# A change to a kernel

A Trainium2 kernel in Tile for eight cores. Each change is traced through the code before it is run; then its result is given, and at the end why.

## The inputs

From the reference program:

~~~python
D_MODEL = 1024
BATCH = 1
SEQ = 256
DEPTH = 1
DEC_BATCH = 1
DEC_SEQ = 1024
PAST_LEN = 128
N_ATT_HEADS = 16
N_KV_GROUPS = 4
ATT_HEAD_DIM = D_MODEL // N_ATT_HEADS
ATT_WIDTH = N_ATT_HEADS * ATT_HEAD_DIM
KV_WIDTH = N_KV_GROUPS * ATT_HEAD_DIM
WINDOW = 128
BLOCK = 128
N_MLSTM_HEADS = 4
MLSTM_WIDTH = D_MODEL
MLSTM_HEAD_DIM = MLSTM_WIDTH // N_MLSTM_HEADS
CHUNK = 128
FORGET_BIAS = 3.0
D_FF = 2816
CONV_WIDTH = 3
EPS = 1e-6
SPLIT_SIZES = (ATT_WIDTH, KV_WIDTH, KV_WIDTH,
               MLSTM_WIDTH, MLSTM_WIDTH, MLSTM_WIDTH, MLSTM_WIDTH,
               2 * N_MLSTM_HEADS, 2 * N_MLSTM_HEADS, 2 * D_MODEL)
IN_WIDTH = int(sum(SPLIT_SIZES))
SPLIT_POINTS = tuple(int(c) for c in np.cumsum(SPLIT_SIZES)[:-1])
kernel_name = "hybrid_bidir_mlstm_swa_encoder"
F32 = jnp.float32
_drawn_inputs = setup_float32
def setup_float32(seed: int = 0) -> dict:
    key = jax.random.key(0)
    ks = jax.random.split(key, 20)
    nrm = lambda k, shape, s: jax.random.normal(k, shape, F32) * s
    gain = lambda k, n: 1.0 + nrm(k, (DEPTH, n), 0.05)
    return {
        "x_prompt": nrm(ks[0], (BATCH, SEQ, D_MODEL), 1.0),
        "x_sample": nrm(ks[1], (DEC_BATCH, DEC_SEQ, D_MODEL), 1.0),
        "pre_mix_norm": gain(ks[2], D_MODEL),
        "w_in": nrm(ks[3], (DEPTH, D_MODEL, IN_WIDTH), D_MODEL ** -0.5),
        "b_in": nrm(ks[4], (DEPTH, IN_WIDTH), 0.02),
        "attn_sink": nrm(ks[5], (DEPTH, N_ATT_HEADS), 0.5),
        "mlstm_norm": gain(ks[6], MLSTM_WIDTH),
        "w_att_branch": nrm(ks[7], (DEPTH, ATT_WIDTH, D_MODEL), ATT_WIDTH ** -0.5),
        "w_mlstm_branch": nrm(ks[8], (DEPTH, MLSTM_WIDTH, D_MODEL), MLSTM_WIDTH ** -0.5),
        "w_out": nrm(ks[9], (DEPTH, D_MODEL, D_MODEL), D_MODEL ** -0.5),
        "post_mix_norm": gain(ks[10], D_MODEL),
        "pre_ffn_norm": gain(ks[11], D_MODEL),
        "w_ffn_up": nrm(ks[12], (DEPTH, D_MODEL, 2 * D_FF), D_MODEL ** -0.5),
        "ffn_conv_w": nrm(ks[13], (DEPTH, CONV_WIDTH, D_FF), CONV_WIDTH ** -0.5),
        "ffn_conv_b": nrm(ks[14], (DEPTH, D_FF), 0.02),
        "w_ffn_down": nrm(ks[15], (DEPTH, D_FF, D_MODEL), D_FF ** -0.5),
        "post_ffn_norm": gain(ks[16], D_MODEL),
    }
def setup_float32(seed=0):
    import zlib
    import numpy as np
    out = dict(_drawn_inputs(seed))
    spreads = {}
    factors = {'attn_sink': 7.523, 'ffn_conv_b': 4.97}
    for name, (base, spread) in spreads.items():
        noise = np.random.default_rng([zlib.crc32(name.encode()), seed]).standard_normal(out[name].shape)
        drawn = base * np.exp(spread * noise) if base else spread * noise
        out[name] = __import__('jax').numpy.asarray(drawn.astype(out[name].dtype))
    for name, factor in factors.items():
        out[name] = (out[name] * factor).astype(out[name].dtype)
    return out
def setup_inputs():
    return {k: jnp.asarray(v).astype(jnp.bfloat16) for k, v in setup_float32(0).items()}
~~~

## The kernel

This version passes the check below. Parts that the changes do not touch are left out, as marked.

~~~python
import numpy as np
import ml_dtypes
import concourse.bass as bass
from concourse import mybir
from concourse.replica_groups import get_cc_xor_peer_info, get_hbm_peer
BF = mybir.dt.bfloat16
F32 = mybir.dt.float32
ACTF = mybir.ActivationFunctionType
ALU = mybir.AluOpType
AX = mybir.AxisListType
EPS = 1e-6
BIG = 1e30
D, FF = 1024, 2816
O_AQ, O_AK, O_AV, O_MQ, O_MK, O_MV, O_MO, O_IF, O_G = 0, 1024, 1280, 1536, 2560, 3584, 4608, 5632, 5648
def input_shard_spec():
    return {}
def _consts():
    p = np.arange(128)
    eye = np.eye(128)
    ij = np.concatenate([eye, eye[:, ::-1]], axis=1).astype(ml_dtypes.bfloat16)
    dist = np.full((128, 4, 128), BIG)
    q, k = p[:, None], p[None, :]
# ... lines 23 to 44 left out
def kernel(tc, ins, outs):
# ... lines 46 to 51 left out
    W = {k: ins[k] for k in ins}
# ... lines 53 to 59 left out
    with ExitStack() as es:
        pool = es.enter_context(tc.sbuf_pool(name="pool", bufs=1))
        wk = es.enter_context(tc.sbuf_pool(name="wk", bufs=2))
        ring1 = es.enter_context(tc.sbuf_pool(name="ring1", bufs=5))
        esP, esA, esM = ExitStack(), ExitStack(), ExitStack()
        ps = esP.enter_context(tc.psum_pool(name="ps", bufs=1))
        pa = esA.enter_context(tc.sbuf_pool(name="pa", bufs=1, reuse_waits="tile"))
        def T(shape, dt=BF, name=None):
            return pool.tile(shape, dt, name=name)
        def TA(shape, dt=BF, name=None):
            return pa.tile(shape, dt, name=name)
        def pmm():
            return ps.tile([128, 512], F32, name="mm", tag="mm", bufs=2)
        def psc():
            return ps.tile([128, 512], F32, name="sc", tag="sc", bufs=2)
        def ptr():
            return ps.tile([128, 1024], BF, name="tr", tag="tr", bufs=2)
        def pacc():
            return ps.tile([128, 512], F32, name="acc", tag="acc", bufs=2)
        def mm(out, pairs):
            n = len(pairs)
            for i, (l, r) in enumerate(pairs):
                nc.tensor.matmul(out, lhsT=l, rhs=r, start=(i == 0), stop=(i == n - 1))
        def wch(ring=None):
            return (ring or ring1).tile([128, 8, 1024], BF, name="wch", tag="wch")
# ... lines 85 to 87 left out
        r_g = T([128, 16], F32, "r_g")
        yrA = T([128, 8, 168], BF, "yrA")
        yrM = T([128, 8, 168], BF, "yrM")
        def wslice(off, mul, n):
            return w_in[:, bass.ds(off + b * mul, n)].rearrange("(k p) c -> p k c", p=128)
        def kp(ap):
            return ap.rearrange("(k p) c -> p k c", p=128)
# ... lines 95 to 142 left out
        S = pid
# ... lines 144 to 178 left out
        def rms_rows(x, np_, col, out, act_sqrt=True):
            junk = wk.tile([128, 1024], BF, name="junk", tag="junk", bufs=1)
            nc.scalar.activation(junk[0:np_, :], x, ACTF.Square, accum_out=ss[0:np_, col:col + 1])
            st = wk.tile([128, 2], F32, name="st", tag="st")
            if act_sqrt:
                nc.scalar.activation(st[0:np_, 0:1], ss[0:np_, col:col + 1], ACTF.Sqrt, scale=1.0 / D, bias=epsc[0:np_, :])
                nc.vector.reciprocal(st[0:np_, 1:2], st[0:np_, 0:1])
            else:
                nc.gpsimd.tensor_scalar(st[0:np_, 0:1], ss[0:np_, col:col + 1], 1.0 / D, EPS, op0=ALU.mult, op1=ALU.add)
                nc.gpsimd.tensor_tensor(st[0:np_, 1:2], st[0:np_, 0:1], half_c[0:np_, :], op=ALU.pow)
            nc.vector.scalar_tensor_tensor(out, x, st[0:np_, 1:2], wbc[0:np_, :], op0=ALU.mult, op1=ALU.mult)
        def warm_pe(n, c=512):
            pd = pmm()
            for _ in range(n):
                nc.tensor.matmul(pd[:, 0:c], lhsT=zer[:, 0:128], rhs=zer[:, 0:c], start=True, stop=True)
        hs, sts = {}, {}
        def t_sq(i):
            x = xt[i]
            st = sts[i] = wk.tile([128, 4], F32, name="st", tag="st")
            junk = wk.tile([128, 1024], BF, name="junk", tag="junk", bufs=1)
            if i == 0:
                nc.scalar.activation(junk[:, 0:512], x[:, 0:512], ACTF.Square, accum_out=st[:, 2:3])
                nc.vector.tensor_tensor_reduce(out=junk[:, 512:1024], in0=x[:, 512:1024], in1=x[:, 512:1024], scale=1.0, scalar=0.0,
                                               op0=ALU.mult, op1=ALU.add, accum_out=st[:, 3:4])
                nc.vector.tensor_tensor(ss[:, 0:1], st[:, 2:3], st[:, 3:4], op=ALU.add)
            else:
                nc.scalar.activation(junk[:], x, ACTF.Square, accum_out=ss[:, i:i + 1])
            nc.scalar.activation(st[:, 0:1], ss[:, i:i + 1], ACTF.Sqrt, scale=1.0 / D, bias=epsc[:])
        def t_xw(i, eng):
            if i in (2, 3):
                hs[i] = (ysM, ysA)[i - 2][:].rearrange("p s c -> p (s c)")[:, 0:1024]
            else:
                hs[i] = wk.tile([128, 1024], BF, name="h", tag="h")[:]
            eng.tensor_tensor(hs[i], xt[i], wbc[:], op=ALU.mult)
        def t_h(i):
            st, h = sts[i], hs[i]
            nc.vector.reciprocal(st[:, 1:2], st[:, 0:1])
            pts = []
            for z in range(2):
                zs = slice(z * 512, z * 512 + 512)
                nc.vector.tensor_scalar(h[:, zs], h[:, zs], st[:, 1:2], None, op0=ALU.mult)
                pt = ptr()
                for k in range(4 * z, 4 * z + 4):
                    nc.tensor.transpose(pt[:, (k % 4) * 128:(k % 4 + 1) * 128], h[:, k * 128:(k + 1) * 128], perm[:])
                pts.append(pt[:, 0:512].rearrange("p (k t) -> p k t", k=4))
            hs[i] = pts
        def t_ev(i):
            nc.scalar.copy(hT[:, 0:4, i * 128:(i + 1) * 128], hs[i][0])
            nc.vector.tensor_copy(hT[:, 4:8, i * 128:(i + 1) * 128], hs[i][1])
        pgv = {}
        def t_mv(i):
            pg = pgv[i] = pmm()
            mm(pg[:, 0:256], [(hT[:, k, i * 128:(i + 1) * 128], wA[:, k, 0:256]) for k in range(8)])
        def t_mve(i):
            nc.vector.tensor_tensor(v[:, i, 0:256], pgv[i][:, 0:256], bbc[:, 0:256], op=ALU.add)
        def t_ai(i):
            pg = pgv[10 + i] = psc()
            mm(pg[:, 0:80], [(hT[:, k, i * 128:(i + 1) * 128], wA[:, k, 256:336]) for k in range(8)])
        def t_aie(i):
            pg = pgv[10 + i]
            nc.vector.tensor_tensor(av[:, i, :], pg[:, 0:64], bbc[:, 256:320], op=ALU.add)
            nc.vector.tensor_tensor(gall[:, i, :], pg[:, 64:80], bbc[:, 320:336], op=ALU.add)
        def proj1(dst, w, c, scale, bc, c0, dve=False):
            pg = pmm()
            mm(pg[:, 0:320], [(w[:, k, c:c + 128], hT[:, k, c0:c0 + 320]) for k in range(8)])
            if dve:
                nc.vector.tensor_scalar(dst[:, c0:c0 + 320], pg[:, 0:320], scale, bcol[:, bc:bc + 1], op0=ALU.mult, op1=ALU.add)
            else:
                nc.scalar.activation(dst[:, c0:c0 + 320], pg[:, 0:320], ACTF.Identity, bias=bcol[:, bc:bc + 1], scale=scale)
# ... lines 248 to 253 left out
        def per_core_cols():
            pt = ptr()
            nc.tensor.transpose(pt[:, 0:9], prow[0:9, :], I_b[0:9, 0:9])
            nc.vector.tensor_scalar(bcol[:, 0:2], pt[:, 0:2], -0.125, None, op0=ALU.mult)
            nc.vector.tensor_copy(bcol[:, 2:4], pt[:, 2:4])
            nc.vector.tensor_scalar(bcol[:, 4:6], pt[:, 4:6], 0.0625, None, op0=ALU.mult)
            nc.vector.tensor_copy(bcol[:, 6:7], pt[:, 6:7])
            nc.vector.tensor_scalar(bcol[:, 7:9], pt[:, 7:9], 16.0, None, op0=ALU.mult)
            nc.gpsimd.tensor_copy(wA[:, :, 400:464], wA[:, :, 336:400])
        def p_ak(c0):
            pg = pmm()
            mm(pg[:, 0:320], [(wA[:, k, 336:464], hT[:, k, c0:c0 + 320]) for k in range(8)])
            for z in range(2):
                zp = slice(z * 64, z * 64 + 64)
                if c0:
                    nc.vector.tensor_scalar(akZ[zp, z, c0:c0 + 320], pg[zp, 0:320], bcol[zp, 6:7], None, op0=ALU.add)
                else:
                    nc.scalar.activation(akZ[zp, z, c0:c0 + 320], pg[zp, 0:320], ACTF.Identity, bias=bcol[zp, 6:7])
        def p_aq(j, c0):
            proj1(aqT[:, j, :], wA, 464 + 128 * j, -0.125, j, c0, c0 > 0)
# ... lines 274 to 290 left out
        def g0():
            for c, e in enumerate((a * 4 + b, (1 - a) * 4 + b, a * 4 + b + 8, (1 - a) * 4 + b + 8)):
                nc.vector.tensor_copy(gsel[:, c, :].unsqueeze(2), gall[:, :, bass.ds(e, 1)])
            nc.vector.tensor_scalar(fx[:, 0, :], gsel[:, 2:4, :].rearrange("p c i -> p (c i)"), 3.0, None, op0=ALU.add)
            nc.scalar.activation(fx[:, 1, :], fx[:, 0, :], ACTF.Abs)
            nc.scalar.activation(fx[:, 2, :], fx[:, 1, :], ACTF.Exp, scale=-1.0)
            nc.scalar.activation(fx[:, 3, :], fx[:, 2, :], ACTF.Ln, bias=1.0)
            nc.vector.scalar_tensor_tensor(lf[:], fx[:, 0, :], 0.0, fx[:, 3, :], op0=ALU.min, op1=ALU.subtract)
            nc.scalar.activation(fx[:, 2, 0:1], fx[:, 3, 0:1], ACTF.Exp)
        E_ = mybir.EngineType
# ... lines 301 to 310 left out
            t_sq(2)
            t_mv(0)
            t_ev(1)
            t_xw(3, nc.vector)
            t_xw(4, nc.gpsimd)
            t_h(2)
            t_mve(0)
            t_sq(3)
            t_mv(1)
            t_ev(2)
            t_h(3)
            t_mve(1)
            t_sq(4)
            t_mv(2)
            t_ai(0)
            t_ev(3)
            t_ai(1)
            t_h(4)
            t_aie(0)
            t_mve(2)
            t_aie(1)
            t_mv(3)
            t_ev(4)
            t_ai(2)
            per_core_cols()
            p_ak(0)
            t_mve(3)
            t_aie(2)
        p_aq(0, 0)
        t_mv(4)
        t_mve(4)
        p_aq(1, 0)
        for i in (3, 4):
            t_ai(i)
            t_aie(i)
        g0()
        p_ak(320)
        nc.gpsimd.memset(ysA[:], 0.0)
        nc.gpsimd.memset(ysM[:], 0.0)
        nsink = T([128, 4], F32, "nsink")
        nc.gpsimd.tensor_scalar(nsink[:], sink16[:], -1.0, None, op0=ALU.mult)
        Dh = TA([128, 4, 512], F32, "Dh")
        for r in range(4):
            nc.gpsimd.tensor_scalar(Dh[:, r, :], dist, tab[:, r:r + 1], None, op0=ALU.mult)
        cf = TA([128, 384], F32, "cf")
        nc.gpsimd.tensor_copy(cf[:, 0:256], cb[:, 512:768])
        nc.gpsimd.tensor_copy(cf[:, 256:384], ij[:, 128:256])
        nc.gpsimd.tensor_copy(I_f32[:], ij[:, 0:128])
        triU, triD, J_f = cf[:, 0:128], cf[:, 128:256], cf[:, 256:384]
        I_f = I_f32[:]
        s_att = TA([128, 640], BF, "s_att")
        s4 = s_att[:, 0:512].rearrange("p (z c) -> p z c", z=2)
        nc.gpsimd.tensor_copy(s4[:, :, 0:128], akZ[:, :, 0:128])
        nc.gpsimd.tensor_copy(s4[:, :, 128:256], akZ[:, :, 512:640])
        nc.gpsimd.tensor_copy(s_att[:, 512:576], av[:, 0, :])
        nc.gpsimd.tensor_copy(s_att[:, 576:640], av[:, 4, :])
        oR = [None, None]
        esC = ExitStack()
        cc = esC.enter_context(tc.collective(
            replica_groups=G8,
            shared_outs=[r_att[:], r_k[:], r_v[:], r_g[:], yrA[:], yrM[:]],
            sems=6))
        def pair_send(sem, sends):
            for arm in tc.SwitchCoreId([mybir.EngineType.Pool], n=128):
                pr = get_hbm_peer(arm.pa)
                to = dict(pid=pr.peer_pid, routing_id=pr.peer_routing_id, dma_engine_mask=pr.peer_dma_mask)
                for dst, src in sends:
                    cc.remote_dma(dst, src, remote_sem=cc.sems[sem], **to)
            cc.wait_inc(cc.sems[sem], 16 * len(sends), acquire=[d for d, _ in sends])
        p_aq(0, 320)
        p_aq(1, 320)
        def chunk(src3, ring=None):
            t = wch(ring)
            nc.sync.dma_start(out=t[:], in_=src3)
            return t
        wg = [chunk(kp(w_in[:, O_G + 1024 * j:O_G + 1024 * (j + 1)])) for j in range(2)]
        gt = T([128, 16, 168], BF, "gt")
        xTo = T([128, 8, 168], BF, "xTo")
        hTo = T([128, 8, 168], BF, "hTo")
        pcol = T([128, 128], F32, "pcol")
        pcb = T([128, 8], BF, "pcb")
        bgh = T([128, 16], F32, "bgh")
        mA = T([128, 8, 168], BF, "mA")
        def f_mo(i):
            pg = pmm()
            mm(pg[:, 0:256], [(hT[:, k, i * 128:(i + 1) * 128], wA[:, k, 720:976]) for k in range(8)] + [(oneb8[:], bbc[:, 336:592])])
            th = wk.tile([128, 256], F32, name="oth", tag="oth")
            nc.scalar.activation(th[:], pg[:, 0:256], ACTF.Tanh, scale=0.5)
            nc.gpsimd.tensor_scalar(og[:, i, :], th[:], 0.5, 0.5, op0=ALU.mult, op1=ALU.add)
        def f_own(h):
            idm = I_b[0:84, 0:84] if h == 0 else J_b[0:84, 44:128]
            hh = wk.tile([128, 1024], BF, name="hh", tag="h")
            rms_rows(xo[h][0:84, :], 84, 5 + h, hh[0:84, :], act_sqrt=False)
            for src, dst in ((xo[h], xTo), (hh, hTo)):
                pt = ptr()
                for k in range(8):
                    nc.tensor.transpose(pt[:, k * 84:(k + 1) * 84], src[0:84, k * 128:(k + 1) * 128], idm)
                nc.vector.tensor_copy(dst[:, :, h * 84:(h + 1) * 84], pt[:, 0:672].rearrange("p (k t) -> p k t", k=8))
            for c in (h * 84, h * 84 + 18):
                nc.gpsimd.tensor_scalar(xTo[:, :, c:c + 1], xTo[:, :, c:c + 1], mL, None, op0=ALU.mult)
        def f_pst():
            pt = ptr()
            nc.tensor.transpose(pt[:, 0:128], pst, I_b)
            nc.vector.tensor_copy(pcol[:], pt[:, 0:128])
            nc.gpsimd.tensor_copy(pcb[:], pcol[:, 24:32])
            nc.gpsimd.tensor_scalar(bgh[:], pcol[:, 0:16], 0.5, None, op0=ALU.mult)
        def f_gate(m):
            pg = pmm()
            w = wg[m // 8]
            mm(pg[:, 0:168], [(w[:, k, (m % 8) * 128:(m % 8 + 1) * 128], hTo[:, k, :]) for k in range(8)])
            th = wk.tile([128, 168], BF, name="gth", tag="gth")
            nc.scalar.activation(th[:], pg[:, 0:168], ACTF.Tanh, scale=0.5, bias=bgh[:, m:m + 1])
            nc.gpsimd.tensor_scalar(gt[:, m, :], th[:], 0.5, 0.5, op0=ALU.mult, op1=ALU.add)
        def ymov(yr, kt, h0, h1):
            bb, j = kt // 2, kt % 2
            return yr[:, 2 * bb + h0:2 * bb + h1, j * 84:(j + 1) * 84]
        def f_wa(m):
            pg = pmm()
            mm(pg[:, 0:168].rearrange("p (a c) -> p a c", a=2), [(wts['wa'][:, k, m * 128:(m + 1) * 128], ymov(yrA, k, 0, 2)) for k in range(8)])
            nc.vector.tensor_tensor(mA[:, m, :], pg[:, 0:168], gt[:, m, :], op=ALU.mult)
        def g1():
            pg = pacc()
            nc.tensor.matmul(pg[:, 0:5], lhsT=triU, rhs=lf[:, 0:5], start=True, stop=True)
            nc.tensor.matmul(pg[:, 5:10], lhsT=triD, rhs=lf[:, 5:10], start=True, stop=True)
            nc.tensor.matmul(pg[:, 16:26], lhsT=ones_f[:], rhs=lf[:], start=True, stop=True)
            nc.vector.tensor_copy(tot[:], pg[:, 16:26])
            nc.vector.memset(pre[:], 0.0)
            for i in (2, 3, 4):
                nc.gpsimd.tensor_tensor(pre[:, i:i + 1], pre[:, i - 1:i], tot[:, i - 1:i], op=ALU.add)
            for i in (3, 2, 1):
                nc.vector.tensor_tensor(pre[:, 5 + i:6 + i], pre[:, 6 + i:7 + i], tot[:, 6 + i:7 + i], op=ALU.add)
            nc.vector.tensor_tensor(Bc[:], pg[:, 0:10], pre[:], op=ALU.add)
            nc.vector.tensor_tensor(u[:], gsel[:, 0:2, :].rearrange("p c i -> p (c i)"), Bc[:], op=ALU.subtract)
        def g2():
            pu = pacc()
            nc.tensor.transpose(pu[0:5, 0:128], u[:, 0:5], I_f)
            nc.tensor.transpose(pu[0:5, 128:256], u[:, 5:10], J_f)
            nc.vector.tensor_copy(ur[0:5, :], pu[0:5, 0:256])
            for d in range(2):
                nc.vector.tensor_tensor_scan(scn[0:5, d * 128:(d + 1) * 128], ur[0:5, d * 128:(d + 1) * 128], ur[0:5, d * 128:(d + 1) * 128],
                                             -BIG, op0=ALU.max, op1=ALU.max)
                nc.vector.tensor_scalar(dg[0:5, d * 5:d * 5 + 5], I_f[0:5, 0:5], scn[0:5, d * 128 + 127:d * 128 + 128], None, op0=ALU.mult)
            nc.vector.tensor_copy(scd[:, ::-1], scn[:, 128:256])
        def g3():
            pb = pacc()
            nc.tensor.matmul(pb[:, 0:10], lhsT=ones_f[:], rhs=dg[:], start=True, stop=True)
            nc.tensor.matmul(pb[:, 10:15], lhsT=scn[:, 0:128], rhs=I_b[:, 0:5], start=True, stop=True)
            nc.tensor.matmul(pb[:, 15:20], lhsT=scd[:], rhs=I_b[:, 0:5], start=True, stop=True)
            nc.vector.tensor_copy(bm[:], pb[:, 0:20])
            nc.vector.memset(cu[:], 0.0)
            nc.vector.memset(sg[:], 0.0)
            for i in (2, 3, 4):
                nc.vector.tensor_tensor(cu[:, i:i + 1], cu[:, i - 1:i], bm[:, i - 1:i], op=ALU.max)
            nc.gpsimd.tensor_copy(sg[:, 0:5], u[:, 0:5])
            nc.gpsimd.tensor_copy(sg[:, 5:6], tot[:, 0:1])
            nc.gpsimd.tensor_tensor(sg[:, 6:7], pre[:, 4:5], tot[:, 4:5], op=ALU.add)
            nc.vector.tensor_tensor(sg[:, 7:8], cu[:, 0:1], bm[:, 0:1], op=ALU.max)
            nc.vector.tensor_tensor(sg[:, 8:9], cu[:, 4:5], bm[:, 4:5], op=ALU.max)
        def f_kx():
            pair_send(1, [(r_k[:], kT[:].rearrange("p j t -> p (j t)")), (r_v[:], v[:].rearrange("p i e -> p (i e)"))])
        def f_gx():
            pair_send(2, [(r_g[:], sg[:])])
        pair_send(0, [(r_att[:], s_att[:])])
        fillers = []
        F = fillers.append
        def fk(j, c0):
            return lambda: proj1(kT[:, j, :], wB, 128 * j, 0.0625, 4 + j, c0, j == 0)
        def fq(j, c0):
            return lambda: proj1(mqT[:, j, :], wB, 256 + 128 * j, 1.0, 2 + j, c0)
        F(fk(0, 0)); F(g1); F(fk(0, 320)); F(fk(1, 0)); F(g2); F(fk(1, 320)); F(f_kx)
        F(fq(0, 0)); F(g3); F(f_gx); F(fq(0, 320)); F(fq(1, 0)); F(fq(1, 320))
        F(f_pst)
        F(lambda: f_own(0))
        F(lambda: f_own(1))
        wts = {}
        F(lambda: wts.update(wa=chunk(kp(W["w_att_branch"][0]))))
        for i in range(5):
            F(lambda i=i: f_mo(i))
        F(lambda: wts.update(wm=chunk(kp(W["w_mlstm_branch"][0])), wo=chunk(kp(W["w_out"][0]))))
        for m in range(16):
            F(lambda m=m: f_gate(m))
        def fill(n):
            for _ in range(n):
                if fillers:
                    fillers.pop(0)()
        pm = esM.enter_context(tc.sbuf_pool(name="pm", bufs=2, reuse_waits="tile"))
        def pm1(shape, dt=BF, name=None):
            return pm.tile(shape, dt, name=name, bufs=1)
        def kb(i0, i1):
            return lambda z: akZ[:, z, i0 * 128:i1 * 128]
        def rk_att(c):
            return lambda z: r_att[:, z * 256 + c:z * 256 + c + 128]
        def avs(i0, i1):
            return [av[:, i, :] for i in range(i0, i1)]
        def segs_of(i):
            if i == 0:
                return [(kb(0, 1), avs(0, 1), 1, 2), (rk_att(0), [r_att[:, 512:576]], 3, 4)]
            if i == 1:
                return [(kb(1, 3), avs(1, 3), 1, 3)]
            if i < 4:
                return [(kb(i - 1, i + 2), avs(i - 1, i + 2), 0, 3)]
            return [(kb(3, 5), avs(3, 5), 0, 2), (rk_att(128), [r_att[:, 576:640]], 3, 4)]
        def to_send(ys, yo, i, scale):
            pt = ptr()
            for j in range(2):
                nc.tensor.transpose(pt[:, j * 128:(j + 1) * 128], yo[:, j * 128:(j + 1) * 128], I_b)
            to_send_evac(ys, pt, i, scale)
        def to_send_evac(ys, pt, i, scale, split=False):
            if split:
                s0 = 2 * (i - 1)
                dst = ys[:, s0:s0 + 2, :].rearrange("p s (j c) -> p j s c", j=2)[:, :, :, 19:83]
                src = pt[:, 0:256].rearrange("p (j s t) -> p j s t", j=2, s=2)
                nc.vector.tensor_tensor(dst, src, scale.unsqueeze(2).unsqueeze(3).to_broadcast([128, 2, 2, 64]), op=ALU.mult)
            for j in range(0 if split else 2):
                if i == 0:
                    dst = ys[:, :, j * 84 + 1:j * 84 + 17]
                    src = pt[:, j * 128:(j + 1) * 128].rearrange("p (s t) -> p s t", s=8)
                else:
                    s0 = 2 * (i - 1)
                    dst = ys[:, s0:s0 + 2, j * 84 + 19:j * 84 + 83]
                    src = pt[:, j * 128:(j + 1) * 128].rearrange("p (s t) -> p s t", s=2)
                if scale is None:
                    nc.vector.tensor_copy(dst, src)
                else:
                    nc.scalar.activation(dst, src, ACTF.Copy, scale=scale[:, j:j + 1])
            y4 = ys[:].rearrange("p s (j c) -> p s j c", j=2)
            if i == 0:
                nc.gpsimd.tensor_copy(y4[:, 1:8, :, 0:1], y4[:, 0:7, :, 16:17])
                nc.gpsimd.tensor_copy(y4[:, 0:7, :, 17:18], y4[:, 1:8, :, 1:2])
            else:
                s0 = 2 * (i - 1)
                e = min(s0 + 2, 7)
                eng = nc.vector if split else nc.gpsimd
                eng.tensor_copy(y4[:, s0 + 1:e + 1, :, 18:19], y4[:, s0:e, :, 82:83])
                f0 = max(s0 - 1, 0)
                eng.tensor_copy(y4[:, f0:s0 + 1, :, 83:84], y4[:, f0 + 1:s0 + 2, :, 19:20])
        blk = {}
        def at_s(p):
            i, rp = order[p // 2], p % 2
            if rp == 0:
                blk[i] = dict(nm=pm.tile([128, 4], F32, name="anm", tag="anm", bufs=3), sm=pm.tile([128, 16], F32, name="asm", tag="asm", bufs=3))
            B = blk[i]
            B[rp] = pm.tile([128, 2, 384], BF, name="P", tag="P", bufs=3)
            for rr in range(2):
                r = 2 * rp + rr
                pS = psc()
                sS = pm.tile([128, 384], F32, name="sS", tag="sS", bufs=3)
                c = 0
                for ks, vl, d0, d1 in segs_of(i):
                    n = len(vl) * 128
                    nc.tensor.matmul(pS[:, c:c + n], lhsT=aqT[:, rp, i * 128:(i + 1) * 128], rhs=ks(rr), start=True, stop=True)
                    c += n
                c = 0
                sg_ = segs_of(i)
                for z, (ks, vl, d0, d1) in enumerate(sg_):
                    n = len(vl) * 128
                    init = nsink[:, r:r + 1] if z == 0 else B["sm"][:, 12 + r:13 + r]
                    acc = B["nm"][:, r:r + 1] if z == len(sg_) - 1 else B["sm"][:, 12 + r:13 + r]
                    nc.vector.tensor_tensor_reduce(out=sS[:, c:c + n], in0=pS[:, c:c + n], in1=Dh[:, r, d0 * 128:d1 * 128],
                                                   scale=1.0, scalar=init, op0=ALU.add, op1=ALU.min, accum_out=acc)
                    c += n
                nc.scalar.activation(B[rp][:, rr, 0:c], sS[:, 0:c], ACTF.Exp, scale=-1.0, bias=B["nm"][:, r:r + 1], accum_out=B["sm"][:, r:r + 1])
            if rp == 1:
                nc.vector.tensor_tensor(B["sm"][:, 4:8], B["nm"][:], nsink[:], op=ALU.subtract)
                nc.scalar.activation(B["sm"][:, 4:8], B["sm"][:, 4:8], ACTF.Exp)
        def at_t(p):
            i, rp = order[p // 2], p % 2
            B = blk[i]
            nb = sum(len(x[1]) for x in segs_of(i))
            pT = ptr()
            for rr in range(2):
                for j in range(nb):
                    nc.tensor.transpose(pT[:, (rr * nb + j) * 128:(rr * nb + j + 1) * 128], B[rp][:, rr, j * 128:(j + 1) * 128], I_b)
            PT = pm.tile([128, 768], BF, name="PT", tag="PT", bufs=3)
            nc.vector.tensor_copy(PT[:, 0:2 * nb * 128], pT[:, 0:2 * nb * 128])
            B[rp] = PT
        def at_v(p):
            i, rp = order[p // 2], p % 2
            B = blk[i]
            vs = [x for s_ in segs_of(i) for x in s_[1]]
            nb = len(vs)
            if rp == 0:
                B["o"] = pacc()
            for rr in range(2):
                r = 2 * rp + rr
                mm(B["o"][:, r * 64:(r + 1) * 64], [(B[rp][:, (rr * nb + j) * 128:(rr * nb + j + 1) * 128], vs[j]) for j in range(nb)])
            if rp == 1:
# ... lines 598 to 600 left out
                yo = pm.tile([128, 256], BF, name="yo", tag="yo")
# ... lines 602 to 605 left out
        def at_step(p):
            if p < 10:
                at_s(p)
            yield
            if 0 <= p - 1 < 10:
                at_t(p - 1)
            yield
            if 0 <= p - 2 < 10:
                at_v(p - 2)
            if p >= 4 and p % 2 == 0:
                i = order[(p - 4) // 2]
                to_send(ysA, blk[i]["yo"], i, None)
# ... lines 618 to 643 left out
        def m_rows():
            for d in range(2):
                src = scn[:, 0:128] if d == 0 else scd[:]
                for i0, i1 in ((0, 1), (1, 5)):
                    pgb = psc()
                    for i in range(i0, i1):
                        nc.tensor.matmul(pgb[:, (i - i0) * 128:(i - i0 + 1) * 128], lhsT=ohb[:, i * 128:(i + 1) * 128], rhs=src, start=True, stop=True)
# ... lines 651 to 658 left out
        def scores(ksrc, n0, n1):
            pS = psc()
            mm(pS[:, 0:n1 - n0], [(ksrc(j), mqT[:, j, n0:n1]) for j in range(2)])
            return pS
# ... lines 663 to 667 left out
        def expw():
            return pm.tile([128, 512], BF, name="ew", tag="ew", bufs=3)
# ... lines 670 to 679 left out
            e = expw()
            nc.scalar.activation(e[:, c:c + 128], Gd[:, 1, jb, :], ACTF.Exp, scale=-1.0, bias=ucol[:, 5 + jb:6 + jb])
            if c > 0:
                nc.scalar.activation(e[:, 0:c], Gb[:, 1, n0:n0 + c], ACTF.Exp, scale=-1.0, bias=ucol[:, 5 + jb:6 + jb])
            nc.vector.tensor_tensor(Adn[:, jb, 0:c + 128], pS[:, 0:c + 128], e[:, 0:c + 128], op=ALU.mult)
        def peer_tile(jb):
            n0, n1 = (0, 128) if jb == 0 else (128, 640)
            pS = scores(lambda j: rk[:, j, jb * 128:(jb + 1) * 128], n0, n1)
            e = expw()
            nc.scalar.activation(e[:, 0:n1 - n0], Gb[:, 1, n0:n1], ACTF.Exp, scale=-1.0, bias=r_g[:, jb:jb + 1])
            nc.vector.tensor_tensor(Apt[:, jb, 0:n1 - n0], pS[:, 0:n1 - n0], e[:, 0:n1 - n0], op=ALU.mult)
        nf = [0]
        fs = {}
        def fin_a(i):
            c = 0 if i == 0 else (i - 1) * 128
            if i == 0:
                up = [(Aup[:, 0, 0:128], v[:, 0, :])]
                dn = [(Adn[:, 0, 0:128], v[:, 0, :]), (Apt[:, 0, 0:128], rv[:, 0, :])]
            else:
                up = [(Aup[:, j, c:c + 128], v[:, j, :]) for j in range(1, i + 1)]
                dn = [(Adn[:, j, c:c + 128], v[:, j, :]) for j in range(i, 5)] + [(Apt[:, j, c:c + 128], rv[:, j, :]) for j in range(1, 5)]
            pal = (pacc, psc, pmm)[nf[0] % 3]
            pU = pal()
            mm(pU[:, 0:257], up)
            pD = pal()
            mm(pD[:, 0:257], dn)
            nf[0] += 1
            fs[i] = dict(pU=pU, pD=pD)
        def fin_d(i, mid=None):
            B = fs[i]
            st = B["st"] = pm.tile([128, 8], F32, name="mst", tag="mst", bufs=5)
            dp = ((0, B["pU"]), (1, B["pD"]))
            for d, p_ in dp:
                nc.vector.scalar_tensor_tensor(st[:, 6 + d:7 + d], p_[:, 256:257], -1.0, flo[:, d * 5 + i:d * 5 + i + 1], op0=ALU.mult, op1=ALU.max)
            if mid:
                mid()
            for d, p_ in dp:
                nc.vector.tensor_tensor(st[:, d:d + 1], p_[:, 256:257], st[:, 6 + d:7 + d], op=ALU.max)
        def fin_r(i):
            B = fs[i]
            st = B["st"]
            nc.vector.reciprocal(st[:, 2:4], st[:, 0:2])
            t1 = B["t1"] = pm.tile([128, 256], F32, name="mt1", tag="mt1", bufs=3)
            nc.scalar.activation(t1[:], B["pU"][:, 0:256], ACTF.Copy, scale=st[:, 2:3])
        def fin_s(i):
            B = fs[i]
            st, t1 = B["st"], B["t1"]
            hb = B["hb"] = pm.tile([128, 256], BF, name="mhb", tag="mhb", bufs=3)
            nc.vector.scalar_tensor_tensor(hb[:], B["pD"][:, 0:256], st[:, 3:4], t1[:], op0=ALU.mult, op1=ALU.add)
            nc.vector.tensor_tensor(hb[:], hb[:], og[:, i, :], op=ALU.mult)
            if i < 4:
                nc.scalar.activation(t1[:], hb[:], ACTF.Square, accum_out=st[:, 5:6])
                nc.gpsimd.tensor_scalar(st[:, 4:5], st[:, 5:6], 256 * EPS, None, op0=ALU.add)
            else:
                nc.vector.tensor_tensor_reduce(out=t1[:], in0=hb[:], in1=hb[:], scale=1.0, scalar=256 * EPS, op0=ALU.mult, op1=ALU.add,
                                               accum_out=st[:, 4:5])
            nc.gpsimd.tensor_tensor(st[:, 6:7], st[:, 4:5], half_c[:], op=ALU.pow)
        def fin_y(i):
            B = fs[i]
            yo = B["yo"] = pm.tile([128, 256], BF, name="yom", tag="yom", bufs=2)
            nc.vector.tensor_scalar(yo[:], B["hb"][:], B["st"][:, 6:7], None, op0=ALU.mult)
        def fin_c(i, split=False):
            pt = ptr()
            for j in range(2):
                nc.tensor.transpose(pt[:, j * 128:(j + 1) * 128], fs[i]["yo"][:, j * 128:(j + 1) * 128], I_b)
            to_send_evac(ysM, pt, i, mnorm, split)
        def wa_mm(m, pg):
            o = pg[:, (m % 3) * 168:(m % 3 + 1) * 168].rearrange("p (a c) -> p a c", a=2)
            mm(o, [(wts['wa'][:, k, m * 128:(m + 1) * 128], ymov(yrA, k, 0, 2)) for k in range(8)])
        def wa_ev(m0, pg, n):
            nc.vector.tensor_tensor(mA[:, m0:m0 + n, :], pg[:, 0:n * 168].rearrange("p (m c) -> p m c", m=n), gt[:, m0:m0 + n, :], op=ALU.mult)
        def fix(yr, halves=(0, 1)):
            y5 = yr[:].rearrange("p (b a) (j c) -> p b a j c", a=2, j=2)
            for a0 in halves:
                for d, s in ((17, 16), (83, 82)):
                    dst = y5[:, :, a0, :, d:d + 1].squeeze(3)
                    src = y5[:, :, 1 - a0, :, s:s + 1].squeeze(3)
                    nc.vector.scalar_tensor_tensor(dst, src, m7, dst, op0=ALU.mult, op1=ALU.add)
        m_carry()
        mt = []
        rows = m_rows()
        for _ in range(4):
            mt.append(lambda: next(rows, None))
        for jb in range(5):
            mt.append(lambda jb=jb: own_tile(jb))
            mt.append(lambda jb=jb: peer_tile(jb))
        for p in range(6, 14):
            for z, _ in enumerate(at_step(p)):
                if z < 2:
                    fill(1)
                if mt:
                    mt.pop(0)()
        incA = cc.remote_dma_broadcast_einops(yrA[:], ysA[:], remote_sem=cc.sems[3], rearrange="R p S f -> S p R f")
        cc.wait_inc(cc.sems[3], incA, acquire=[yrA[:]])
        while mt:
            mt.pop(0)()
            mt and mt.pop(0)()
            fill(1)
        while fillers:
            fill(1)
        up_w = W["w_ffn_up"][0]
        wu = [None] * 6
        def up_chunk(c, ring):
            n = 512 if c < 5 else 256
            t = wch(ring)
            if c:
                gate_src = yrA if c == 1 else yrM
                nc.gpsimd.tensor_copy(t[0:1, 0, 0:1], gate_src[0:1, 0, 0:1])
                nc.gpsimd.tensor_copy(t[0:1, 0, 512:513], gate_src[0:1, 0, 0:1])
            nc.sync.dma_start(out=t[:, :, 0:n], in_=kp(up_w[:, c * 512:c * 512 + n]))
            nc.sync.dma_start(out=t[:, :, 512:512 + n], in_=kp(up_w[:, FF + c * 512:FF + c * 512 + n]))
            wu[c] = t
        up_chunk(0, ring1)
        with tc.manual_schedule(engines={E_.PE, E_.DVE, E_.Activation, E_.Pool, E_.SP}):
            for i in range(3):
                fin_a(i)
            fin_d(0)
            fin_r(0)
            fin_d(1)
            fin_r(1)
            fin_s(0)
            fin_a(3)
            fin_d(2)
            fin_r(2)
            up_chunk(1, ring1)
            fin_s(1)
            fin_a(4)
            fin_d(3, lambda: fin_y(0))
            fin_r(3)
            fix(yrA)
            fin_s(2)
            fin_c(0)
            wa0, wa1, wa2 = pmm(), pmm(), pacc()
            wa_mm(0, wa0)
            wa_mm(1, wa0)
            fin_d(4, lambda: fin_y(1))
            fin_r(4)
            fin_s(3)
            fin_c(1)
            wa_mm(2, wa0)
            fin_y(2)
            fin_s(4)
            fin_c(2)
            wa_mm(3, wa1)
            fin_y(3)
            fin_c(3, True)
            wa_mm(4, wa1)
            fin_y(4)
            fin_c(4, True)
            wa_mm(5, wa1)
            wa_mm(6, wa2)
            wa_mm(7, wa2)
            incM = cc.remote_dma_broadcast_einops(yrM[:], ysM[:], remote_sem=cc.sems[4], rearrange="R p S f -> S p R f")
            cc.wait_inc(cc.sems[4], incM, acquire=[yrM[:]])
            wa_ev(0, wa0, 3)
            wa_ev(3, wa1, 3)
            wa_ev(6, wa2, 2)
        esC.close()
        esM.close()
        esA.close()
        esP.close()
        ps = es.enter_context(tc.psum_pool(name="psb", bufs=1))
        pbp = es.enter_context(tc.sbuf_pool(name="pbp", bufs=1, reuse_waits="tile"))
        wkb = es.enter_context(tc.sbuf_pool(name="wkb", bufs=2, reuse_waits="tile"))
        ring2 = es.enter_context(tc.sbuf_pool(name="ring2", bufs=3, reuse_waits="tile"))
        def TB(shape, dt=BF, name=None):
            return pbp.tile(shape, dt, name=name)
        def pb_():
            return ps.tile([128, 512], F32, name="b", tag="b", bufs=6)
        def ptb():
            return ps.tile([128, 1024], BF, name="tb", tag="b", bufs=6)
        def pacc2():
            return ps.tile([128, 512], F32, name="ac2", tag="ac2", bufs=2)
        bgc, wpm, wpf, wpo = pcol[:, 0:16], pcol[:, 16:24], pcol[:, 24:32], pcol[:, 32:40]
        cw = [pcol[:, 40 + 22 * t:62 + 22 * t] for t in range(3)]
        cbv = pcol[:, 106:128]
        wd = [None] * 3
        def dn_chunk(c, ring):
            n = 8 if c < 2 else 6
            t = wch(ring)
            nc.sync.dma_start(out=t[:, 0:n, :], in_=kp(W["w_ffn_down"][0, c * 1024:c * 1024 + n * 128, :]))
            wd[c] = t
        up_chunk(2, ring2)
        up_chunk(3, ring2)
        up_chunk(4, ring2)
        up_chunk(5, ring1)
        mg = TB([128, 8, 168], BF, "mg")
        x1 = TB([128, 8, 168], BF, "x1")
        h2 = TB([128, 8, 168], BF, "h2")
        xw = TB([128, 8, 168], BF, "xw")
        rs2 = TB([128, 168], F32, "rs2")
        wpfB = TB([128, 8, 84], BF, "wpfB")
        nc.gpsimd.tensor_copy(wpfB[:], pcb[:].unsqueeze(2).to_broadcast([128, 8, 84]))
        def bc(col, n, w):
            return col.unsqueeze(2).to_broadcast([128, n, w])
        def merge(h, q):
            c0 = h * 84
            pg = pb_()
            p3 = pg[:, 0:336].rearrange("p (m t) -> p m t", m=4)
            for m4 in range(4):
                m = q * 4 + m4
                mm(p3[:, m4, :], [(wts['wm'][:, k, m * 128:(m + 1) * 128], ymov(yrM, k, h, h + 1).squeeze(1)) for k in range(8)])
            t = wkb.tile([128, 4, 84], BF, name="mgt", tag="mgt")
            nc.vector.tensor_tensor(t[:], p3, gt[:, 8 + q * 4:12 + q * 4, c0:c0 + 84], op=ALU.mult)
            nc.vector.tensor_tensor(mg[:, q * 4:q * 4 + 4, c0:c0 + 84], t[:], mA[:, q * 4:q * 4 + 4, c0:c0 + 84], op=ALU.add)
        def warm(func, src=None):
            d = wkb.tile([1, 1], F32, name="warm", tag="warm")
            nc.scalar.activation(d[:], epsc[0:1, :] if src is None else src, func, scale=1.0 if src is None else 0.0)
        def wo_mm(h, q, pg, m4s):
            for m4 in m4s:
                m = q * 4 + m4
                mm(pg[:, m4 * 84:(m4 + 1) * 84], [(wts['wo'][:, k, m * 128:(m + 1) * 128], mg[:, k, h * 84:h * 84 + 84]) for k in range(8)])
        class MixNorm:
            def __init__(self, h):
                self.h = h
                self.c = slice(h * 84, h * 84 + 84)
                self.sq = wkb.tile([128, 8, 84], BF, name="sqa", tag="sq", bufs=3)
                self.ow = wkb.tile([128, 8, 84], BF, name="ow", tag="ow")
            def evac(self, q, pg):
                sl = slice(q * 4, q * 4 + 4)
                p3 = pg[:, 0:336].rearrange("p (m t) -> p m t", m=4)
                nc.scalar.activation(self.sq[:, sl, :], p3, ACTF.Square)
                nc.vector.tensor_tensor(self.ow[:, sl, :], p3, bc(wpm[:, sl], 4, 84), op=ALU.mult)
            def ss(self, sq):
                pn = pacc2()
                mm(pn[:, 0:84], [(onesb[:], sq[:, m, :]) for m in range(8)])
                s_ = wkb.tile([128, 84], F32, name="rs", tag="rs")
                nc.scalar.activation(s_[:], pn[:, 0:84], ACTF.Sqrt, scale=1.0 / D, bias=epsc[:])
                return s_
            def ss1(self):
                self.s1 = self.ss(self.sq)
            def norm1(self):
                ow, c = self.ow, self.c
                rs = wkb.tile([128, 84], F32, name="rr", tag="rr")
                nc.vector.reciprocal(rs[:], self.s1[:])
                self.sq2 = wkb.tile([128, 8, 84], BF, name="sqb", tag="sq", bufs=3)
                qs = [slice(q * 4, q * 4 + 4) for q in range(2)]
                for sl in qs:
                    nc.vector.tensor_tensor(ow[:, sl, :], ow[:, sl, :], rs[:].unsqueeze(1).to_broadcast([128, 4, 84]), op=ALU.mult)
                for sl in qs:
                    nc.vector.tensor_tensor(x1[:, sl, c], ow[:, sl, :], xTo[:, sl, c], op=ALU.add)
                for sl in qs:
                    nc.vector.tensor_tensor(xw[:, sl, c], x1[:, sl, c], wpfB[:, sl, :], op=ALU.mult)
            def sqr2(self, q):
                sl = slice(q * 4, q * 4 + 4)
                nc.scalar.activation(self.sq2[:, sl, :], x1[:, sl, self.c], ACTF.Square)
            def ss2(self):
                self.s2 = self.ss(self.sq2)
            def norm2(self):
                nc.vector.reciprocal(rs2[:, self.c], self.s2[:])
            def h2(self):
                nc.gpsimd.tensor_tensor(h2[:, :, self.c], xw[:, :, self.c], rs2[:, self.c].unsqueeze(1).to_broadcast([128, 8, 84]), op=ALU.mult)
        dn_chunk(0, ring1)
        dn_chunk(1, ring1)
        f = TB([128, 22, 2, 82], BF, "f")
        NU = 5
        def up_mm(i, pg, h0, h1):
            src = xw if i < NU else h2
            w = wu[i // 4]
            ca = (i % 4) * 128
            mm(pg[:, h0 * 84:h1 * 84], [(w[:, k, ca:ca + 128], src[:, k, h0 * 84:h1 * 84]) for k in range(8)])
            s4 = src[:].rearrange("p k (a c) -> p k a c", a=2)
            o = pg[:, 168 + h0 * 82:168 + h1 * 82].rearrange("p (a c) -> p a c", c=82)
            mm(o, [(w[:, k, 512 + ca:512 + ca + 128], s4[:, k, h0:h1, 1:83]) for k in range(8)])
        def up_a(i):
            U = ups[i]
            if i < NU:
                asb = wkb.tile([128, 168], F32, name="asb", tag="asb", bufs=3)
                nc.vector.tensor_tensor(asb[:], U["pg"][:, 0:168], rs2[:], op=ALU.mult)
                base = asb[:]
            else:
                base = U["pg"][:, 0:168]
            U["sh"] = lambda off0, off1: bass.AP(tensor=base.tensor, offset=base.offset + off0, ap=[base.ap[0], [84 + off1 - off0, 2], [1, 82]])
            cv = U["cv"] = wkb.tile([128, 2, 82], F32, name="cv", tag="cv", bufs=3)
            nc.scalar.activation(cv[:], U["sh"](1, 1), ACTF.Copy, scale=cw[1][:, i:i + 1])
        def up_b1(i):
            U = ups[i]
            cv = U["cv"]
            nc.vector.scalar_tensor_tensor(cv[:], U["sh"](0, 2), cw[0][:, i:i + 1], cv[:], op0=ALU.mult, op1=ALU.add)
        def up_b2(i):
            U = ups[i]
            cv = U["cv"]
            nc.vector.scalar_tensor_tensor(cv[:], U["sh"](2, 0), cw[2][:, i:i + 1], cv[:], op0=ALU.mult, op1=ALU.add)
            ge = U["ge"] = wkb.tile([128, 2, 82], F32, name="ge", tag="ge", bufs=3)
            nc.scalar.activation(ge[:], cv[:], ACTF.Gelu_apprx_tanh, bias=cbv[:, i:i + 1])
        def up_c(i):
            U = ups[i]
            ge = U["ge"]
            dst = ge[:] if i < NU else f[:, i, :, :]
            nc.vector.tensor_tensor(dst, ge[:], U["pg"][:, 168:332].rearrange("p (a c) -> p a c", a=2), op=ALU.mult)
            if i < NU:
                nc.gpsimd.tensor_tensor(f[:, i, :, :], ge[:], rs2[:].rearrange("p (a c) -> p a c", a=2)[:, :, 1:83], op=ALU.mult)
        g = []
        x1T = [TB([82, 1024], BF, f"x1T{h}") for h in range(2)]
        def res_rows(h):
            if h == 0:
                src = x1[:, :, 1:83]
            else:
                xr = wkb.tile([128, 8, 84], BF, name="xr", tag="ow")
                nc.gpsimd.tensor_copy(xr[:, :, 81::-1], x1[:, :, 85:167])
                src = xr[:, :, 0:82]
            pt = ptb()
            for m in range(8):
                nc.tensor.transpose(pt[0:82, m * 128:(m + 1) * 128], src[:, m, :], I_b)
            nc.scalar.copy(x1T[h][:], pt[0:82, :])
        n0, n1_ = MixNorm(0), MixNorm(1)
        ups = [dict() for _ in range(22)]
        with tc.manual_schedule(engines={E_.PE, E_.DVE, E_.Activation}):
            warm(ACTF.Sqrt)
            fix(yrM, (0,))
            merge(0, 0)
            fix(yrM, (1,))
            merge(0, 1)
            merge(1, 0)
# ... lines 994 to 1031 left out
            for i in range(24):
# ... lines 1033 to 1043 left out
                if i == NU:
                    dn_chunk(2, ring1)
                if i in (8, 10):
                    res_rows((i - 8) // 2)
                if i == 12 or i == 16:
                    g.append(wch(ring2))
                    nc.gpsimd.memset(g[-1][0:82], 0.0)
# ... lines 1051 to 1053 left out
        def down_alloc(nb):
            return [pb_() for _ in range(nb)]
        def dmm(po, h, m, k0, k1):
            per = 8 // len(po)
            for k in range(k0, k1):
                nc.tensor.matmul(po[m // per][:, (m % per) * 82:(m % per + 1) * 82], lhsT=wd[k // 8][:, k % 8, m * 128:(m + 1) * 128],
                                 rhs=f[:, k, h, :], start=(k == 0), stop=(k == 21))
        def fin_evac(h, po, q, sq, ow):
            per = 8 // len(po)
            sl = slice(q * per, q * per + per)
            p3 = po[q][:, 0:per * 82].rearrange("p (m t) -> p m t", m=per)
            dst = (lambda t_: t_[:, sl, 0:82]) if h == 0 else (lambda t_: t_[:, sl, 81::-1])
            nc.scalar.activation(dst(sq), p3, ACTF.Square)
            nc.vector.tensor_tensor(dst(ow), p3, bc(wpo[:, sl], per, 82), op=ALU.mult)
# ... lines 1068 to 1080 left out
        def store_piece(h, c0, c1, eng):
            base = 0 if h == 0 else 128
            def ov(ap, p):
                v_ = ap.rearrange("(s p) d -> p s d", p=p)
                return v_ if h == 0 else v_[:, ::-1, :]
            so = ov(outs[1][0, base * 4:base * 4 + 512, :], 64)
            po_ = ov(outs[0][0, base:base + 128, :], 16)
            s0, p0 = (18, 0) if h == 0 else (0, 66)
            nc.sync.dma_start(out=so[:, :, c0:c1], in_=g[h][s0:s0 + 64, :, c0:c1])
            eng.dma_start(out=po_[:, :, c0:c1], in_=g[h][p0:p0 + 16, :, c0:c1])
        def fin_tail(h, sq, ow):
# ... lines 1092 to 1098 left out
            st = wkb.tile([128, 2], F32, name="fst", tag="fst")
# ... lines 1100 to 1104 left out
            tmp = wkb.tile([128, 8, 84], BF, name="ftmp", tag="sq", bufs=3)
# ... lines 1106 to 1108 left out
            P = [(0, 512, 2 * h), (512, 1024, 2 * h + 1)]
# ... lines 1110 to 1114 left out
        sqf = [wkb.tile([128, 8, 84], BF, name="sqf", tag="sq", bufs=3) for _ in range(2)]
        owf = [wkb.tile([128, 8, 84], BF, name="owf", tag="ow") for _ in range(2)]
# ... lines 1117 to 1134 left out
~~~

## The check

Each version is built for the chip and then run in the instruction-level simulator with its race detector on. The run must end, and the outputs must be finite and agree with the reference within bounds. A version can fail by a data race, a semaphore race, a deadlock, NaN or inf, wrong values, a read of memory that it has not written, or a refusal by the build. The simulator fills memory that was never written with NaN and refuses most reads of bytes that still belong to an earlier tile. Tile gives a tile its slot at its first write; tiles of one tag take their slots in the order in which the code first writes them, while other ready work may be reordered; a deadlock over slots is found when the kernel is built. The race detector takes semaphore waits and drains, with what follows from them, as order. Queue order serves between TensorE's matmuls and transposes, except in the row-tile case below; on another engine it does not order a compute instruction's write after an earlier compute instruction's read, whatever the distance. It also counts as data races, when nothing orders them, two engines on one PSUM bank and 32-partition quadrant, reads included; two matmuls from different row tiles of one tiling mode into one bank and quadrant; and two Pool instructions in which different Q7 cores both read or both write the same 16 partitions, the cores being counted from each operand's start partition. A wait on an engine's compute instruction covers its earlier compute instructions. Most reads of SBUF or PSUM bytes last written under another tensor's name are refused, padding included.

## Change 1, to the kernel above

~~~diff
--- before.py
+++ after.py
@@ -414,8 +414,8 @@
             nc.vector.tensor_copy(pcol[:], pt[:, 0:128])
             nc.gpsimd.tensor_copy(pcb[:], pcol[:, 24:32])
             nc.gpsimd.tensor_scalar(bgh[:], pcol[:, 0:16], 0.5, None, op0=ALU.mult)
-        def f_gate(m):
-            pg = pmm()
+        def f_gate(m, pg=None):
+            pg = pg or pmm()
             w = wg[m // 8]
             mm(pg[:, 0:168], [(w[:, k, (m % 8) * 128:(m % 8 + 1) * 128], hTo[:, k, :]) for k in range(8)])
             th = wk.tile([128, 168], BF, name="gth", tag="gth")
@@ -487,7 +487,7 @@
         for i in range(5):
             F(lambda i=i: f_mo(i))
         F(lambda: wts.update(wm=chunk(kp(W["w_mlstm_branch"][0])), wo=chunk(kp(W["w_out"][0]))))
-        for m in range(16):
+        for m in range(12):
             F(lambda m=m: f_gate(m))
         def fill(n):
             for _ in range(n):
@@ -810,6 +810,7 @@
             fin_s(2)
             fin_c(0)
             wa0, wa1, wa2 = pmm(), pmm(), pacc()
+            f_gate(12, ps.tile([128, 512], F32, name="trf", tag="tr", bufs=2))
             wa_mm(0, wa0)
             wa_mm(1, wa0)
             fin_d(4, lambda: fin_y(1))
@@ -822,13 +823,16 @@
             fin_c(2)
             wa_mm(3, wa1)
             fin_y(3)
+            f_gate(13, psc())
             fin_c(3, True)
             wa_mm(4, wa1)
             fin_y(4)
+            wa_mm(5, wa1)
             fin_c(4, True)
-            wa_mm(5, wa1)
             wa_mm(6, wa2)
+            f_gate(14, psc())
             wa_mm(7, wa2)
+            f_gate(15, psc())
             incM = cc.remote_dma_broadcast_einops(yrM[:], ysM[:], remote_sem=cc.sems[4], rearrange="R p S f -> S p R f")
             cc.wait_inc(cc.sems[4], incM, acquire=[yrM[:]])
             wa_ev(0, wa0, 3)
~~~

### Trace

1. The diff, hunk by hunk.
- `f_gate(m, pg=None)`: the PSUM tile may now come from the caller; otherwise `pmm()`.
- `for m in range(12)`: gates 12 to 15 leave the filler list, which is emptied before the manual schedule.
- After `wa0, wa1, wa2`: `f_gate(12, ...)` on a new F32 `[128, 512]` tile of tag "tr".
- After `fin_y(3)`: `f_gate(13, psc())`, tag "sc".
- `wa_mm(5, wa1)` moves ahead of `fin_c(4, True)`.
- `f_gate(14, psc())` goes before `wa_mm(7)` and `f_gate(15, psc())` after it. Each gate reads `wg[1]`, `hTo` and `bgh`, and writes `gth` and `gt[:, m, :]`.

2. Operands of a moved gate. The output is `pg[:, 0:168]`, F32, 672 bytes, inside one 2 KiB bank. "trf" is 512 × 4 = 2048 bytes, the same as `ptr()` at 1024 × 2. Tanh reads PSUM on ScalarE; the Pool step reads `th` in SBUF and writes `gt` in SBUF, so Pool never touches PSUM. `hTo`, `bgh` and `wg[1]` are written by fillers and chunks before the block. All legal.

3. Does the "tr" ring stall? Its order is fin_c(0), trf, fin_c(1), fin_c(2), fin_c(3), fin_c(4) over two slots. fin_c(1) takes fin_c(0)'s slot after its ScalarE evacuation, issued earlier. fin_c(2) takes trf's slot after gate 12's Tanh, also earlier. No cycle from this tag.

4. Does the "sc" ring stall? `nf` picks pacc, psc, pmm, pacc, psc, so blocks 1 and 4 hold sc: U1, D1, then U4, D4. Gates 13 and 14 reuse U4 and D4. U4's last reader is `fin_r(4)`, written before gate 13; D4's is `fin_s(4)`, written before gate 14. Gate 15 follows gate 13's Tanh. This tag orders itself too.

5. Are `gt` rows 12 to 15 written in time? `wa_ev` reads `gt[:, 0:8]` only. `merge` reads `gt[:, 8 + q * 4:12 + q * 4, ...]` after the block, so rows 12 to 15 are needed only at q = 1. That read follows the Pool writes in code order.

6. Who else needs the memory of `wg[1]`? `w = wg[m // 8]`, so m = 8 to 15 read `wg[1]`, a "wch" tile of `ring1`, `bufs=5`. Printed first writes of that ring: wg0, wg1, wa, wm, wo, filling five slots; sixth `up_chunk(0, ring1)`; seventh `up_chunk(1, ring1)`.
- Sixth: wg0's last reader is `f_gate(7)`, a filler, so a slot frees before the block.
- Seventh: before the change wg1 was freed by filler `f_gate(15)`. Now its last reader is `f_gate(15, psc())` near the block's end.

7. Could the seventh tile use any other slot? wa is read until `wa_mm(7, wa2)`; wm and wo are read by `merge` and `wo_mm` after the block; the sixth slot holds `wu[0]`, read later by `up_mm`. The earliest release of any of the five is therefore `wa_mm(7)` or `f_gate(15)`, both at the end of the PE order. Slot choice does not rescue it.

8. Does something on the way to that release wait on chunk 1? Its first write is Pool's `nc.gpsimd.tensor_copy(t[0:1, 0, 0:1], ...)`. Pool is in the `manual_schedule` engine list, so its written order is kept. Behind that copy on Pool sits fin_s(1): `nc.gpsimd.tensor_tensor(st[:, 6:7], st[:, 4:5], half_c[:], op=ALU.pow)`. `fin_y(1)` on VectorE reads `st[:, 6:7]`, and `fin_c(1)` transposes that `yo` on PE. On PE `fin_c(1)` stands before wa_mm(2) to wa_mm(7) and gates 13 to 15.

9. First trip: fin_s(0)'s pow precedes `up_chunk(1)`, so fin_c(0), gate 12, wa_mm(0) and wa_mm(1) can go. Next PE needs fin_c(1), hence Pool's pow, hence the chunk copy, hence release of a slot by `f_gate(15)` or `wa_mm(7)`, which are behind fin_c(1) on PE. The circle is closed. In the old order wg1 was free, so the copy waited only for `yrA`.

10. The moved `wa_mm(5, wa1)` reads `yrA` and `wa`, both ready, and fills columns 336 to 504 of wa1, read by `wa_ev(3, wa1, 3)` later. Harmless.

11. Weighing: the slot cycle holds on every schedule because PE and Pool order are fixed and every alternative slot is held at least as long. It is met when the build allocates slots, ahead of any run. Forecast: a deadlock over ring1's "wch" slots at `up_chunk(1, ring1)`.

Verdict before the run: it deadlocks (chance of passing: 3 in 100).

### Result

The version deadlocked.

~~~text
concourse.bass_interp.DeadlockException: Deadlock detected!
Tile wch_2031 (needed by I-2032, InstTensorCopy from kernel.py::787) is waiting for a slot of tag 'wch' (without tag= or offset=, a tile's tag is its name) of pool 'ring1' (bufs=5); all of that tag's slots are held by wch_1518, wch_1724, wch_1726, wch_1958, wch_548.
If the tiles on a line above must be live at the same time, raise bufs= for their tag or give some of them another tag.
Core 0, ins I-2033, InstTensorCopy from kernel.py::788 deadlocked waiting for instruction I-2032, InstTensorCopy from kernel.py::787 to start in instruction I-2033
Core 0, ins I-2034, InstDMACopy from kernel.py::789 deadlocked waiting for instruction I-2032, InstTensorCopy from kernel.py::787 to complete in instruction I-2034
Core 0, ins I-2035, InstDMACopy from kernel.py::790 deadlocked waiting for instruction I-2033, InstTensorCopy from kernel.py::788 to complete in instruction I-2035
Core 0, ins I-2035, InstDMACopy from kernel.py::790 deadlocked waiting for instruction I-2034, InstDMACopy from kernel.py::789 to start in instruction I-2035
Core 0, ins I-2040, InstTensorScalarPtr from kernel.py::732 deadlocked waiting for instruction I-2033, InstTensorCopy from kernel.py::788 to start in instruction I-2040
Core 0, ins I-2041, InstTensorTensor from kernel.py::736 deadlocked waiting for instruction I-2040, InstTensorScalarPtr from kernel.py::732 to complete in instruction I-2041
Core 0, ins I-2071, InstTensorScalarPtr from kernel.py::732 deadlocked waiting for instruction I-2041, InstTensorTensor from kernel.py::736 to start in instruction I-2071
Core 0, ins I-2072, InstTensorTensor from kernel.py::736 deadlocked waiting for instruction I-2071, InstTensorScalarPtr from kernel.py::732 to complete in instruction I-2072
Core 0, ins I-2078, InstTensorCopy from kernel.py::538 deadlocked waiting for instruction I-2072, InstTensorTensor from kernel.py::736 to start in instruction I-2078
[cut]
~~~

## Trying a fix

Steps 8 and 9 found this: `wch_2031` is chunk 1, whose Pool copy I-2032 lacks one of `ring1`'s five slots, and the pow I-2041 is stuck behind it. The copy must stand behind `f_gate(15, psc())`; placing it after the `yrM` broadcast also leaves that send unblocked.

~~~diff
--- before.py
+++ after.py
@@ -802,5 +802,4 @@
             fin_d(2)
             fin_r(2)
-            up_chunk(1, ring1)
             fin_s(1)
             fin_a(4)
@@ -836,4 +835,5 @@
             incM = cc.remote_dma_broadcast_einops(yrM[:], ysM[:], remote_sem=cc.sems[4], rearrange="R p S f -> S p R f")
             cc.wait_inc(cc.sems[4], incM, acquire=[yrM[:]])
+            up_chunk(1, ring1)
             wa_ev(0, wa0, 3)
             wa_ev(3, wa1, 3)
~~~

All readers of `wg[1]` and `wa` now precede the copy, and no matmul of the block waits for it, so slots come free. Its order before `up_chunk(5, ring1)` stays, and no tile is added. New is that the copy's read of `yrA` is written after `fix(yrA)`, which writes other columns. The risk left is a race or a second cycle that the first one hid, perhaps in the left-out lines; the "tr" and "sc" orders look sound. Chance of passing: 88 in 100.

The patched version passed the check.

The run confirms that moving the call removes the slot cycle, and it shows no second fault; the patched version was not run on a chip. The patch cures the fault for the check, keeps the moved gates, and gives up chunk 1's early load. "The copy must stand behind `f_gate(15, psc())`" is too strong: by the printed lines, just before that call would do, since `wa_mm(7, wa2)` frees wa's slot. That place was not tried.

## Why change 1 failed

A ring tile can be first written only once a slot of its tag is free, and under `tc.manual_schedule` a write that waits for one holds everything written behind it in the region on its engine, if that engine is in the `manual_schedule` engine list. The slot rule comes from the message, the held order from the code. In the passing kernel all gates were fillers, drained before the block, so wg1's slot was free when chunk 1's copy came.

On a chip. The build stops while the instructions are being ordered, so no program exists and nothing reaches a chip.

The trace in hindsight. The forecast was right. Steps 6 to 9 decided it. One clause of step 11 is false: not every alternative slot is held at least as long as wg1, since wa is last read by `wa_mm(7, wa2)`, which stands before `f_gate(15, psc())`. Both stand behind `fin_c(1)` on PE, so the cycle holds all the same. The failing result does not settle steps 3 and 4 on tags "tr" and "sc", but the patched version keeps the moved gates and their PSUM tiles as they are and passes, so those rings do not stall there. Step 10's moved `wa_mm(5, wa1)` is likewise kept. The trace named no second fault. It took the printed chunks as the ring's only tiles, which the five holders do not contradict, and the calls of `wo_mm` and `up_mm` named in step 7 fall in left-out lines after the block.

To carry over. When a reader of a ring tile is moved later, find the next tile of that tag and check that its first write is not ordered, on a fixed-order engine, ahead of work the moved reader depends on, unless another slot of the tag comes free without that work.
